# A change to a kernel

A Trainium2 kernel in raw Bass. Each change is traced through the code before it is run; then its result is given, and at the end why.

## The inputs

From the reference program:

~~~python
D_MODEL = 1024
BATCH = 1
SEQ = 256
DEPTH = 1
MIX_WIDTH = D_MODEL
RWKV_WIDTH = MIX_WIDTH // 2
POOL_WIDTH = MIX_WIDTH - RWKV_WIDTH
HEAD_SIZE = 64
N_HEADS = RWKV_WIDTH // HEAD_SIZE
D_DECAY_LORA = max(32, int(round(1.8 * RWKV_WIDTH ** 0.5 / 32)) * 32)
D_AAA_LORA = max(32, int(round(1.8 * RWKV_WIDTH ** 0.5 / 32)) * 32)
D_GATE_LORA = max(32, int(round(0.6 * RWKV_WIDTH ** 0.8 / 32)) * 32)
POOL_WINDOWS = (2, 4, 8, 16)
N_POOL_GROUPS = len(POOL_WINDOWS)
POOL_GROUP = POOL_WIDTH // N_POOL_GROUPS
D_FF = 256 * ((8 * D_MODEL // 3 + 255) // 256)
SPLIT_SIZES = (RWKV_WIDTH, RWKV_WIDTH, RWKV_WIDTH, D_DECAY_LORA, D_AAA_LORA, D_GATE_LORA, POOL_WIDTH)
RWKV_COLS = sum(SPLIT_SIZES[:6])
IN_COLS = sum(SPLIT_SIZES)
RMS_EPS = 1e-6
GN_EPS = 64e-5
L2_EPS = 1e-12
MIX_WIDTH_2 = D_MODEL
HEAD_DIM = 64
SWA_Q_HEADS = 8
SWA_KV_HEADS = 2
SWA_GROUP = SWA_Q_HEADS // SWA_KV_HEADS
WINDOW = 128
BLOCK = 128
DIFF_HEADS = 4
DIFF_VDIM = 2 * HEAD_DIM
Q_BLOCK = 128
def setup_inputs(seed=0):
    out = dict(first_inputs(seed))
    for name, value in second_inputs(seed + 1).items():
        if name != "x":
            out[name + "_2"] = value
    return out
def setup_inputs(seed=0):
    import zlib
    import numpy as np
    out = dict(_drawn_inputs(seed))
    spreads = {}
    factors = {'w_lora_up': 5.965,
     'a0': 3.165,
     'ln_b': 2.758,
     'g_mix_2': 3.094,
     'sinks_2': 8.0,
     'g_diff_2': 5.406,
     'g_cross_2': 8.0,
     'g_mem_2': 8.0,
     'g_mlp_2': 9.703,
     'g_final_2': 7.953}
    for name, (base, spread) in spreads.items():
        noise = np.random.default_rng([zlib.crc32(name.encode()), seed]).standard_normal(out[name].shape)
        drawn = base * np.exp(spread * noise) if base else spread * noise
        out[name] = __import__('jax').numpy.asarray(drawn.astype(out[name].dtype))
    for name, factor in factors.items():
        out[name] = (out[name] * factor).astype(out[name].dtype)
    return out
~~~

## The kernel

This version passes the check below. Parts that the changes do not touch are left out, as marked.

~~~python
import math
from contextlib import ExitStack
import numpy as np
import concourse.bass as bass
from concourse import mybir
F32 = mybir.dt.float32
F32R = mybir.dt.float32r
I32 = mybir.dt.int32
ALU = mybir.AluOpType
ACT = mybir.ActivationFunctionType
AX_X = mybir.AxisListType.X
P = 128
D = 1024
T = 256
NT = T // P
KC = D // P
RW = 512
NF = RW // P
FF = 2816
FC = FF // P
# ... lines 21 to 35 left out
RING = 6
LEAD = 4
B_FFN1 = 0
B_WIN = B_FFN1 + 3 * FC
N_WIN = 18
B_WOUT = B_WIN + N_WIN
# ... lines 42 to 46 left out
B_WOUT2 = B_WIN2 + N_WIN2
B_CQ = B_WOUT2 + KC
B_CO = B_CQ + KC
# ... lines 50 to 60 left out
N_VEC = _at
# ... lines 62 to 102 left out
def build(nc, t, out):
    ctx = ExitStack()
    with ctx:
        def sb(name, shape, dt=F32):
            return ctx.enter_context(nc.sbuf_tensor(name, shape, dt))
# ... lines 108 to 110 left out
        X = sb("X", [P, NT, D])
        XT = sb("XT", [P, KC, 2 * T], F32R)
        H = sb("H", [P, 3, 2 * T], F32R)
        CON = sb("CON", [P, N_CONST])
        VEC = sb("VEC", [P, P])
# ... lines 116 to 121 left out
        PS = [ctx.enter_context(nc.psum_tensor(f"ps{i}", [P, 512], F32)) for i in range(8)]
# ... lines 123 to 129 left out
        def con(name, rows=P):
            a, n = CONST_COLS[name]
            return CON[0:rows, a:a + n]
        def vec(name, i=0):
            c = VEC_ROWS[name] + i
            return VEC[:, c:c + 1]
        ident = con("ident")
        DIAG = ar(0, NT, P)
        GL, GS, SG, UL, US, HS = (ar(2048 + 768 * k, 3, T) for k in range(6))
# ... lines 139 to 144 left out
        SS, MS, RR = SMALL[:, 328:330], SMALL[:, 332:334], SMALL[:, 334:336]
        RFAC = SMALL[:, 380:382]
        RMEM = SMALL[:, 382:384]
# ... lines 148 to 177 left out
        PP = ar(EX + 2852, NF, PAD + T)
        PB = [ar(EX + 1312, NF, PAD + T), ar(1024 * 10, NF - 1, PAD + T)]
# ... lines 180 to 237 left out
        def sems(names):
            return [ctx.enter_context(nc.semaphore(n)) for n in names.split()]
        unit_used, quarter_used, hi_ready, lo_ready = \
            sems("unit_used quarter_used hi_ready lo_ready")
# ... lines 242 to 244 left out
        vec_tp, vec_ready, ss, rms, xn, tp, xt_hi = \
            sems("vec_tp vec_ready ss rms xn tp xt_hi")
        xt_ready, x_upd, rrb_mm, rrb_ready, fac_ready = \
            sems("xt_ready x_upd rrb_mm rrb_ready fac_ready")
        g_low, g_raw, g_sum, silu, u_low, u_sum, h_val, h_hi, h_ready = \
            sems("g_low g_raw g_sum silu u_low u_sum h_val h_hi h_ready")
# ... lines 251 to 264 left out
        mean_mm, gd_ready, var_mm, gn_inv, gn_mm, gn_std, bias_ready, gain_ready, y_val, y_hi, yt_ready = \
            sems("mean_mm gd_ready var_mm gn_inv gn_mm gn_std bias_ready gain_ready y_val y_hi yt_ready")
# ... lines 267 to 277 left out
        x_in = [ctx.enter_context(nc.semaphore(f"x_in{i}")) for i in range(NT)]
# ... lines 279 to 289 left out
        NTP = {"ffn1": 0, "mix": 1, "ffn2": 2, "mem": 3, "mix2": 4, "cross": 5, "mlp": 6}
        UPD = {"mix": 1, "ffn2": 2, "mix2": 4, "cross": 5, "mlp": 6}
        RRB_N = {"ffn1": 1, "mix": 2, "ffn2": 3, "mem": 4, "mix2": 5}
# ... lines 293 to 295 left out
                ("diff", 0, [0, 2, 4, 6]), ("diff", 0, [1, 3, 5, 7])]
        BLOCKS = [[(j, m, kb) for m in range(2) for kb in range(2)] for j in range(4)] + \
                 [[(j, m, 0) for m in range(4)] for j in (4, 5)] + \
                 [[(j, m, kb) for m in range(2) for kb in range(2)] for j in (6, 8)] + \
# ... lines 300 to 306 stand in the diff
        ORDER = list(range(6, 12)) + list(range(6))
        GROUPS = [6, 7, 8, 0, 1, 2, 3, 4, 5]
        BLOCK_AT = {b: (g, i) for g, bs in enumerate(BLOCKS) for i, b in enumerate(bs)}
        @block.sync
        def _(sp):
            def load(n, dn, src):
                if n >= RAW:
                    sp.wait_ge(lo_ready, n - RAW + 1 + dn)
                dst = raw[:, n % RAW, :]
                if len(src.shape) == 3:
                    dst = dst.rearrange("p (c n) -> p c n", c=src.shape[1])
                sp.dma_start(dst, src).then_inc(raw_full[n % RAW], 16)
            def cols(name, lo=None):
                v = t[name][0].rearrange("(c p) n -> p c n", p=P)
                return v[:, :, lo:lo + P] if lo is not None else v
            def rows(name):
                return t[name][0].rearrange("(j p) n -> p j n", p=P)
            sp.dma_start(CON[:, 0:N_FIRST], t["consts"][:, 0:N_FIRST]).then_inc(const_in, 16)
            sp.dma_start(FIRST, t["ffn1_norm"][0].rearrange("(a b) -> a b", b=P)).then_inc(first_in, 16)
            for tt in range(NT):
                sp.dma_start(X[:, tt, :], t["x"][0, tt * P:(tt + 1) * P, :]).then_inc(x_in[tt], 16)
            for n in range(RAW):
                load(n, 0, cols(("ffn1_w_gate", "ffn1_w_up")[n % 2], (n // 2) * P))
            def load_ffn(b, pre, first):
                g, u, d = pre + "_w_gate", pre + "_w_up", pre + "_w_down"
# ... lines 332 to 338 stand in the diff
                            if m == 0:
                                src = cols(u)[:, :, bass.ds(i * (2 * P) + (k + 1) * P, P)]
                            elif m == 1:
                                src = rows(d)[:, bass.ds(i * 2 + k, 1), :]
# ... lines 343 to 351 stand in the diff
            for i, c in enumerate((4, 5, 6, 7, 0, 1, 2, 3)):
                load(B_WOUT + i, 0, rows("w_out")[:, c:c + 1, :])
            load_ffn(B_FFN2, "ffn2", False)
            sp.wait_ge(x_upd, 4 * 2)
            sp.dma_start(GFIN, t["final_norm"].rearrange("(a n) -> a n", a=1).broadcast_to([P,
                D])).then_inc(gain_in, 16)
            sp.dma_start(MEMX, t["mem_2"][0].rearrange("(a p) n -> p a n", p=P)).then_inc(mem_in, 16)
            for i in range(N_CKV):
                load(B_CKV + i, 0, cols("w_ckv_2", i * P))
            for i in range(N_WIN2):
                load(B_WIN2 + i, 0, cols("w_in_2", i * P))
# ... lines 363 to 369 left out
            up, down = cols("w_up_2"), rows("w_down_2")
# ... lines 371 to 377 left out
            sp.wait_ge(x_upd, 4 * 5)
            sp.dma_start(GFIN, t["g_final_2"].rearrange("(a n) -> a n", a=1).broadcast_to([P,
                D])).then_inc(gain_in, 16)
            for tt in range(NT):
                sp.wait_ge(x_upd, 4 * 8 - 2 + 2 * tt)
                sp.dma_start(out[0, tt * P:(tt + 1) * P, :], X[:, tt, :]).then_inc(out_done, 16)
            sp.wait_ge(out_done, 32)
        @block.tensor
        def _(pe):
            def mm(o, st, mv, start=True, stop=True):
                return pe.matmul(o, st, mv, start=start, stop=stop, skip_group_check=True)
            def a_unit(n, dn, bank, after=None):
# ... lines 390 to 397 stand in the diff
                last.then_inc(unit_used, 1)
            def a_unit_summed(n, bank, after=None):
# ... lines 400 to 407 stand in the diff
                    last = mm(bank[:, 0:T], wlo[:, s, cs], XT[:, c, 0:T], start=False, stop=(c == KC - 1))
                last.then_inc(unit_used, 1)
            def row_scale(bank, q):
                if q == 1:
                    pe.wait_ge(warm_set, 2)
                pe.wait_ge(xn, q)
                mm(bank[:, 0:T], ONES, DIAG.rearrange("p a b -> p (a b)")).then_inc(rrb_mm, 1)
            def b_half(n, dn, act, tt, start=False, stop=False):
                pe.wait_ge(lo_ready, n + 1 + dn)
                s = n % RING
                hi = act[:, tt * P:(tt + 1) * P]
                lo = act[:, T + tt * P:T + (tt + 1) * P]
                for st, wt, a, z in ((hi, whi, start, False), (hi, wlo, False, False), (lo, whi, False, stop)):
                    for h in range(2):
                        last = mm(PS[2 * tt + h][:, :], st, wt[:, s, 512 * h:512 * h + 512], start=a, stop=z)
                if tt == NT - 1:
                    last.then_inc(unit_used, 1)
                return last
            def b_unit(n, dn, act, start=False):
                for tt in range(NT):
                    b_half(n, dn, act, tt, start)
            def b_banks(n, act, tt, quarters):
                pe.wait_ge(lo_ready, n + 1)
                s = n % RING
                hi = act[:, tt * P:(tt + 1) * P]
                lo = act[:, T + tt * P:T + (tt + 1) * P]
                for h in range(2):
                    ws = slice(512 * h, 512 * h + 512)
                    bank = PS[2 * tt + h]
                    mm(bank[:, :], hi, whi[:, s, ws], start=False, stop=False)
                    mm(bank[:, :], hi, wlo[:, s, ws], start=False, stop=False)
                    last = mm(bank[:, :], lo, whi[:, s, ws], start=False, stop=True)
                    if h < quarters:
                        last.then_inc(quarter_used, 1)
                return last
# ... lines 443 to 465 stand in the diff
                    if J + j >= 2:
                        pe.wait_ge(h_ready, J + j - 1 + dj)
                    a_unit(b + n, dn, PS[4 + j % 2], after)
                    a_unit(b + n + 1, dn, PS[6 + j % 2])
                def down(j, n, dn=0, dj=0, **k):
                    pe.wait_ge(h_ready, J + j + 1 + dj)
                    b_unit(b + n, dn, H[:, j % 2, :], **k)
                gate_up(0, 0, after=("ffn1", "ffn2")[f])
                row_scale(PS[0], RRB_N[("ffn1", "ffn2")[f]])
# ... lines 475 to 496 stand in the diff
                    pe.wait_ge(lora_act, 4)
                    if f >= 2:
                        pe.wait_ge(sa_done, f - 1)
# ... lines 500 to 506 left out
                for i in range(N_WIN):
# ... lines 508 to 512 left out
                    if i == 4:
                        pe.wait_ge(rrb_ready, RRB_N["mix"])
# ... lines 515 to 571 left out
                def tiles(p):
# ... lines 573 to 669 left out
                def fill_in():
                    nonlocal fill
                    n, tt = fill // 2, fill % 2
                    pe.wait_ge(yt_ready, max(n + 1, 2 * tt + 2))
# ... lines 674 to 744 left out
                deviations(1)
                for c in range(4):
                    pe.wait_ge(yt_ready, 4 + 1)
                    if c < 3:
# ... lines 749 to 760 stand in the diff
                    k = i - KC
                    if k >= 2:
                        pe.wait_ge(ct_ev, k - 1)
                    for tt in range(NT):
                        last = pe.transpose(PS[6 + i % 2][:, tt * P:(tt + 1) * P], CTM[:, i % 2, tt * P:(tt + 1) * P],
                                            ident)
                    last.then_inc(ct_mm, 1)
                for i in range(N_CKV):
                    if i == 2:
                        pe.wait_ge(x_upd, 4 * 3)
                    if i >= 4:
                        pe.wait_ge(c_sum, i - 3)
                    a_unit(B_CKV + i, 0, PS[Q_BANKS[i % 4]], None if i else "mem")
                    if i == 1:
                        row_scale(PS[6], RRB_N["mem"])
                    if i == 8:
                        pe.wait_ge(rrb_ready, RRB_N["mem"])
                        row_scale(PS[6], RRB_N["mix2"])
                    if i - 1 == KC:
                        pe.wait_ge(rrb_ready, RRB_N["mix2"])
                    if i - 1 >= KC:
# ... lines 782 to 788 stand in the diff
                        if i >= 4:
                            pe.wait_ge(q_sum, i - 3)
                        a_unit(B_WIN2 + i, 0, PS[Q_BANKS[i % 4]], None if i else "mix2")
                    k = i - 1
# ... lines 793 to 795 left out
                    if k == 5 or k >= 14:
                        if n_vt >= 2:
                            pe.wait_ge(vt_ev, n_vt - 1)
                        for tt in range(NT):
                            last = pe.transpose(PS[7 - 4 * (n_vt % 2)][:, tt * P:(tt + 1) * P], QKV[:, k, tt * P:(tt + 1) * P], ident)
# ... lines 801 to 877 left out
                for n in range(NT):
                    pe.wait_ge(od_norm, n + 1)
                for b in range(2):
                    for h in (2 * b, 2 * b + 1):
                        for n in range(NT):
# ... lines 883 to 896 stand in the diff
                    a_unit(B_CQ + i, 0, PS[C_BANKS[i % 4]], None if i else "cross")
                    if i == 0:
                        pe.wait_ge(x_upd, 4 * 5)
                for j in range(4):
# ... lines 901 to 909 left out
                for h in range(4):
                    pe.wait_ge(cp_ready, 3 + h // 2)
                    for kb in range(2):
                        for n in range(NT):
# ... lines 914 to 917 left out
                for h in range(4):
                    pe.wait_ge(pt_ev, 9 + h + 1)
                    for d in range(2):
                        for kb in range(2):
                            last = mm(PS[4 + h][:, d * T:(d + 1) * T], CVT[:, kb, h * 2 * P + d * P:h * 2 * P + (d + 1) * P],
# ... lines 923 to 934 stand in the diff
                        pe.wait_ge(r_ready, j - 2 + dj)
                    a_unit(B_MLP + n, dn, PS[4 + j % 3], after)
                def down(j, n, dn=0, dj=0, **k):
                    pe.wait_ge(r_ready, j + 1 + dj)
                    b_unit(B_MLP + n, dn, H[:, j % 3, :], **k)
                up(0, 0, after="mlp")
                up(1, 1)
                down(0, 2, start=True)
                up(2, 3)
                down(1, 4)
                up(3, 5)
                down(2, 6)
                with pe.Fori(0, 9) as i:
                    for k in range(3):
                        up(4 + k, 7 + 2 * k, i * 6, i * 3)
                        down(3 + k, 8 + 2 * k, i * 6, i * 3)
                up(31, 61)
                down(30, 62)
                pe.wait_ge(r_ready, FC2)
                b_last(B_MLP + 63, H[:, 31 % 3, :])
            pe.wait_ge(const_in, 16)
# ... lines 956 to 973 stand in the diff
        def _(act):
            def split_hi(n, i=None):
                c = 16 * (n // RAW + 1)
                act.wait_ge(raw_full[n % RAW], c if i is None else i * (16 * RING // RAW) + c)
                if n >= RING:
                    act.wait_ge(unit_used, n - RING + 1 if i is None else i * RING + (n - RING + 1))
                act.activation(whi[:, n % RING, :], raw[:, n % RAW, :], ACT.Copy).then_inc(hi_ready, 1)
            splits = Count()
            def split_to(n):
                while splits.n < min(n, N_UNITS):
                    split_hi(splits.n)
                    splits.next()
            def norm_sums(q, src, upd, tiles=range(NT)):
                if q and 0 in tiles:
                    act.activation(SMALL[:, 346 + q:347 + q], con("eps"), ACT.Sqrt)
                for tt in tiles:
                    if upd:
                        act.wait_ge(x_upd, 4 * (upd - 1) + 2 * tt + 2)
                    if q == 0:
                        act.wait_ge(x_in[tt], 16)
                    if q + tt:
                        act.wait_ge(ss, 2 * q + tt)
                    act.activation(SQJ, src[:, tt, :], ACT.Square, accum_out=SS[:, tt:tt + 1]).then_inc(ss, 1)
                    act.wait_ge(ss, 2 * q + tt + 1)
                    act.activation(MS[:, tt:tt + 1], SS[:, tt:tt + 1], ACT.Sqrt, scale=1.0 / D,
                                   bias=con("eps" if q in RMS_NORMS else "eps_block")).then_inc(rms, 1)
            def row_scale(dst, bank, q):
# ... lines 1001 to 1021 stand in the diff
                            split_hi(n, i)
                            if i is None:
                                splits.n = n + 1
                    if j < FC - 1:
                        next_split(0)
                    act.wait_ge(unit_used, b + n_gate + 1 + dn)
                    if J + j >= 2:
                        act.wait_ge(g_raw, J + j - 1 + dj)
                    act.activation(GL[:, q, :], PS[4 + q][:, T:2 * T], ACT.Copy).then_inc(g_low, 1)
                    if j < FC - 1:
                        next_split(1)
                    if j == 0:
                        if f == 0:
                            act.activation(SMALL[:, 356:357], con("eps"), ACT.Silu)
                        row_scale(RRB_FFN, PS[0], RRB_N[("ffn1", "ffn2")[f]])
                    act.wait_ge(unit_used, b + n_up + 1 + dn)
                    if J + j >= 2:
                        act.wait_ge(u_sum, J + j - 1 + dj)
                    act.activation(UL[:, q, :], PS[6 + q][:, T:2 * T], ACT.Copy).then_inc(u_low, 1)
                    act.wait_ge(g_sum, J + j + 1 + dj)
                    if J + j >= 2:
# ... lines 1043 to 1051 stand in the diff
                        next_split(0)
                        next_split(1)
                if f:
                    act.activation(SMALL[:, 357:358], con("eps"), ACT.Silu)
                split_to(b + LEAD)
                chunk(0)
                chunk(1)
                with act.Fori(0, 9) as i:
# ... lines 1060 to 1071 left out
            def low(i, n, bank, dst, sem_low, sem_sum, base=0):
                split_to(n + LEAD + 1)
                act.wait_ge(unit_used, n + 1)
                if base + i >= 2:
                    act.wait_ge(sem_sum, base + i - 1)
                act.activation(dst[:, i % 2, :], bank[:, T:2 * T], ACT.Copy).then_inc(sem_low, 1)
            def mix():
                def lerp(k):
# ... lines 1080 to 1083 left out
                    act.activation(WDF[:, k % 2, :], WRAW[:, k % 2, 0:T], ACT.Copy, scale=mu).then_inc(w_lerp, 1)
                def lora(f):
                    wa, gate = PS[6 - 6 * (f % 2)], PS[7 - 6 * (f % 2)]
                    act.wait_ge(lora_mm, 2 * f + 1)
                    act.activation(SW[:, f, :], wa[:, 0:T], ACT.Sigmoid, bias=vec("w0", f)).then_inc(sw_done, 1)
                    act.activation(AA[:, f, :], wa[:, T:2 * T], ACT.Sigmoid, bias=vec("a0", f)).then_inc(sa_done, 1)
                    act.wait_ge(lora_mm, 2 * f + 2)
                    act.activation(GG[:, f, :], gate[:, 0:T], ACT.Copy).then_inc(sg_done, 1)
                def key(f):
                    act.wait_ge(w_mix, 2 + f + 1)
                    act.activation(SQ[:, f, :], PK[:, f, :], ACT.Square, scale=vec("k_k", f)).then_inc(sq_ready, 1)
                    act.activation(KK[:, f, :], PK[:, f, :], ACT.Copy, scale=vec("k_k", f)).then_inc(ec_base, 1)
# ... lines 1096 to 1101 left out
                for i in range(N_WIN):
# ... lines 1103 to 1105 left out
                    if i == 2:
# ... lines 1107 to 1109 left out
                        act.activation(LW[32:64, :], LBUF[32:64, 0, :], ACT.Copy).then_inc(lora_act, 1)
# ... lines 1111 to 1117 left out
                    if i == 13:
                        act.wait_ge(cc_ready, NF)
                        act.wait_ge(ssq_mm, 1)
                        act.activation(IP[:, :, :], CC[:, :, :], ACT.Exp, scale=-LN_DECAY).then_inc(dec_done, 1)
                    if i == 14:
                        act.wait_ge(ec_ready, NF + 1)
                        act.activation(EC[:, :, :], EC[:, :, :], ACT.Exp, scale=LN_DECAY).then_inc(dec_done, 1)
                        act.activation(CC[:, :, :], CC[:, :, :], ACT.Exp, scale=LN_DECAY).then_inc(dec_done, 1)
                        act.activation(FAC, FAC, ACT.Exp, scale=LN_DECAY).then_inc(dec_done, 1)
                    if i == 15:
                        act.wait_ge(nrm_turn, 1)
                        act.activation(MXR, PS[7][0:8, 0:T], ACT.Copy).then_inc(nrm_inv, 1)
                def to_tokens(b):
                    act.wait_ge(tok_mm, b + 1)
                    dst = (VTOK[:, 0, :], VTOK[:, 1, :], BTOK, KTOK)[b]
                    act.activation(dst, PS[2 + b % 2][:, :], ACT.Copy).then_inc(tok_ev, 1)
# ... lines 1134 to 1141 left out
                def first(n):
                    f = F_ORDER[n]
                    act.wait_ge(x1_mm, n + 1)
                    act.activation(XY[:, f, 0:T], PS[2 * f][:, 0:T], ACT.Copy).then_inc(x1_ev, 1)
                def outer(n):
                    f = F_ORDER[n]
                    act.wait_ge(mm_mm, n + 1)
                    for hh in range(2):
                        act.activation(MM[:, f, hh, :, :], four(PS[2 * f + hh][:, :]), ACT.Copy).then_inc(mm_ev, 1)
                def merged(k, p):
                    act.wait_ge(xy_mm, 2 * (k - 1) + p + 1)
                    for f in PAIRS[p]:
                        if k < 5:
                            act.activation(XY[:, f, :], PS[2 * f + 1][:, :], ACT.Copy).then_inc(xy_ev, 1)
                        else:
                            act.activation(YZ[f // 2][TOP, 4 * (f % 2):4 * (f % 2) + 4, TOP],
                                           four(PS[2 * f + 1][TOP, T:2 * T]), ACT.Copy)
                            act.activation(XY[TOP, f, 0:T], PS[2 * f + 1][TOP, 0:T], ACT.Copy).then_inc(xy_ev, 1)
                def sixth(p):
                    act.wait_ge(t6_mm, p + 1)
                    act.activation(TP[BOTTOM, p::2, :], PS[4 + 2 * p][BOTTOM, :].rearrange("p (a b) -> p a b", a=2),
                                   ACT.Copy).then_inc(t6_ev, 1)
                def pooling(k):
                    act.wait_ge(pool_mm, k + 1)
                    for g in (2 * k, 2 * k + 1):
                        act.activation(XT[:, 4 + g, 0:T], PS[2 * k][:, (g % 2) * T:(g % 2 + 1) * T], ACT.Copy,
                                       scale=vec("pool_scale", g)).then_inc(pool_hi, 1)
                def rest_of(c):
                    act.wait_ge(s_r_mm, c + 1)
                    act.activation(RU[c][:, 0, :], PS[4][:, :], ACT.Copy).then_inc(s_r_ev, 1)
# ... lines 1172 to 1212 left out
                def outward(c):
                    act.wait_ge(s_y_mm, c + 1)
                    act.activation(YO[:, :, c * P:(c + 1) * P], four(PS[7][:, :]), ACT.Copy).then_inc(s_y_ev, 1)
# ... lines 1216 to 1237 left out
            def attention():
# ... lines 1239 to 1253 left out
                for i in range(N_WIN2 + 1):
# ... lines 1255 to 1260 left out
                    if k == 5 or k >= 14:
                        act.wait_ge(vt_mm, n_vt + 1)
                        for tt in range(NT):
                            ins = act.activation(VT2[:, tt, n_vt * P:(n_vt + 1) * P],
                                                 PS[7 - 4 * (n_vt % 2)][:, tt * P:(tt + 1) * P], ACT.Copy,
                                                 scale=RR[:, tt:tt + 1])
# ... lines 1267 to 1305 left out
                act.activation(ODS, ODS, ACT.Sqrt, scale=1.0 / P, bias=con("eps_block")).then_inc(od_std, 1)
# ... lines 1307 to 1311 left out
                for h in range(4):
                    act.wait_ge(odt_mm, h // 2 + 1)
                    ins = act.activation(XT[:, 4 + h, 0:T], PS[4 + h // 2][:, (h % 2) * T:(h % 2 + 1) * T], ACT.Copy,
                        scale=GD8)
# ... lines 1316 to 1319 left out
            def value(i):
                k = i - KC
                act.wait_ge(ct_mm, k + 1)
                for tt in range(NT):
                    ins = act.activation(CVT[:, tt, k * P:(k + 1) * P], PS[6 + i % 2][:, tt * P:(tt + 1) * P], ACT.Copy,
                                         scale=RMEM[:, tt:tt + 1])
                ins.then_inc(ct_ev, 1)
            def cross():
# ... lines 1328 to 1342 left out
                for h in range(4):
                    act.wait_ge(pt_mm, 9 + h + 1)
                    act.activation(CPT[:, h, :], PS[4 + h][:, :], ACT.Copy).then_inc(pt_ev, 1)
# ... lines 1346 to 1353 left out
            def mlp():
                def chunk(j, i=None):
# ... lines 1356 to 1361 left out
                    act.wait_ge(unit_used, B_MLP + max(0, 2 * j - 1) + 1 + dn)
                    if j >= 3:
                        act.wait_ge(r_sum, j - 2 + dj)
                    act.activation(UL[:, q, :], PS[4 + q][:, T:2 * T], ACT.Copy).then_inc(r_low, 1)
                    act.wait_ge(h_val, 2 * FC + j + 1 + dj)
                    if j >= 3:
                        act.wait_ge(unit_used, B_MLP + 2 * (j - 3) + 2 + 1 + dn)
                    act.activation(H[:, q, 0:T], HS[:, q, :], ACT.Copy).then_inc(r_hi, 1)
# ... lines 1370 to 1387 left out
            act.wait_ge(vec_ready, 1)
# ... lines 1389 to 1393 left out
            act.wait_ge(vec_ready, 2)
# ... lines 1395 to 1409 left out
        def _(dve):
            own = Count()
            add, sub, mul, mx, mn = ALU.add, ALU.subtract, ALU.mult, ALU.max, ALU.min
            def split_lo(n, i=None):
                dve.wait_ge(hi_ready, n + 1 if i is None else i * RING + (n + 1))
                if n >= RING:
                    dve.wait_ge(unit_used, n - RING + 1 if i is None else i * RING + (n - RING + 1))
# ... lines 1417 to 1419 left out
            def split_to(n):
                while splits.n < min(n, N_UNITS):
                    split_lo(splits.n)
                    splits.next()
            def norm_in_place(q, tiles=range(NT)):
                for tt in tiles:
# ... lines 1426 to 1428 left out
                    for h in range(2):
                        xs, hs = X[:, tt, 512 * h:512 * h + 512], slice(512 * h, 512 * h + 512)
                        dve.scalar_tensor_tensor(xs, xs, RR[:, tt:tt + 1], GFIN[:, hs], mul, mul).then_inc(x_upd, 1)
            def norm_scale(q, factor=None, nth=None, squared=False, rr=RR):
                dve.wait_ge(rms, 2 * q + 2)
                if nth:
                    dve.wait_ge(rrb_mm, nth - 1)
# ... lines 1436 to 1441 left out
                if nth:
                    for tt in range(NT):
                        ins = dve.tensor_scalar(DIAG[:, tt, :], ident, rr[:, tt:tt + 1], None, mul)
# ... lines 1445 to 1448 left out
            def rest(c, ps, scale=None):
                hi = XT[:, c, 0:T].bitcast(F32)
                if scale is None:
# ... lines 1452 to 1468 stand in the diff
                        dve.wait_ge(unit_used, end)
                    tt = k // 2
                    xs = X[:, tt, (k % 2) * 512:(k % 2 + 1) * 512]
                    if scale:
                        dve.scalar_tensor_tensor(xs, PS[k][:, :], RFAC[:, tt:tt + 1], xs, mul, add).then_inc(x_upd, 1)
                    else:
                        dve.tensor_tensor(xs, PS[k][:, :], xs, add).then_inc(x_upd, 1)
# ... lines 1476 to 1490 left out
            def position_part(part):
# ... lines 1492 to 1502 left out
                else:
# ... lines 1504 to 1513 left out
                    dve.tensor_scalar(GD8, vec("g_diff_2"), 1.0 - LAM_INIT, None, mul).then_inc(own_dve, own.next())
            def ffn(b, f):
                J = FC * f
                def chunk(j, i=None):
# ... lines 1518 to 1527 left out
                    dve.wait_ge(g_low, J + j + 1 + dj)
                    if J + j >= 2:
                        dve.wait_ge(silu, J + j - 1 + dj)
                    dve.tensor_tensor(GS[:, q, :], PS[4 + q][:, 0:T], GL[:, q, :], add).then_inc(g_raw, 1)
                    dve.wait_ge(g_raw, J + j + 1 + dj)
                    if j == 0:
                        dve.wait_ge(rrb_ready, RRB_N[("ffn1", "ffn2")[f]])
                    dve.tensor_tensor(GS[:, q, :], GS[:, q, :], RRB_FFN, mul).then_inc(g_sum, 1)
                    if j < FC - 1:
                        next_split(1)
                    dve.wait_ge(u_low, J + j + 1 + dj)
                    dve.tensor_tensor(US[:, q, :], PS[6 + q][:, 0:T], UL[:, q, :], add).then_inc(u_sum, 1)
                    dve.wait_ge(u_sum, J + j + 1 + dj)
                    dve.wait_ge(silu, J + j + 1 + dj)
# ... lines 1542 to 1552 stand in the diff
                chunk(0)
                chunk(1)
                with dve.Fori(0, 8) as i:
                    for k in range(2):
# ... lines 1557 to 1561 left out
                chunk(19)
                if f:
                    position_part(2)
                chunk(20)
# ... lines 1566 to 1574 stand in the diff
                update_x(2 * f + 1, b + 66, f + 1)
            def mix():
                CC8 = CC.rearrange("p f (c s) -> p (f c) s", c=2)
                ka, mu = VEC_ROWS["k_a"], VEC_ROWS["mu_shift"]
                dve.tensor_scalar(OMK, VEC[:, ka:ka + NF], -1.0, 1.0, mul, add).then_inc(omk_ready, 1)
                dve.tensor_scalar(OMM, VEC[:, mu:mu + 14], -1.0, 1.0, mul, add).then_inc(own_dve, own.next())
# ... lines 1581 to 1613 left out
                for i in range(N_WIN):
                    split_to(min(B_WIN + i + LEAD + 1, B_WOUT))
                    dve.wait_ge(unit_used, B_WIN + i + 1)
                    if i == 0:
                        dve.wait_ge(rrb_ready, RRB_N["mix"])
# ... lines 1619 to 1664 left out
                def window_sum(k):
                    n, first = 1 << k, k - k % 2
                    dst = PB[k % 2][:, first:, 2 * n - 1:]
                    if k == 0:
                        src = PP
                    else:
                        src = PB[1 - k % 2][:, k - (1 - k % 2):, :]
# ... lines 1672 to 1734 left out
                def pooling(k):
                    dve.wait_ge(pool_hi, 2 * k + 2)
                    for g in (2 * k, 2 * k + 1):
                        rest(4 + g, PS[2 * k][:, (g % 2) * T:(g % 2 + 1) * T], vec("pool_scale", g)).then_inc(yt_ready, 1)
# ... lines 1739 to 1793 left out
                def lower(c):
                    cs = slice(c * P, (c + 1) * P)
                    dve.wait_ge(y_hi, c + 1)
                    dve.tensor_tensor(XT[:, 0:4, T + c * P:T + (c + 1) * P], YO[:, :, cs], XT[:, 0:4, cs].bitcast(F32),
                                      sub).then_inc(yt_ready, 1)
# ... lines 1799 to 1807 left out
                split_to(B_WOUT + RING + 1)
                finish(0)
                centre(1)
                lower(0)
                split_to(B_WOUT + RING + 2)
# ... lines 1813 to 1821 stand in the diff
                for i in range(N_CKV):
                    split_to(B_CKV + i + LEAD + 1)
                    dve.wait_ge(c_low, i + 1)
                    k = i - KC
# ... lines 1826 to 1829 left out
                    if k < 0:
                        if i == 0:
                            dve.wait_ge(rrb_ready, RRB_N["mem"])
# ... lines 1833 to 1839 left out
                dve.wait_ge(rrb_ready, RRB_N["mix2"])
# ... lines 1841 to 1929 left out
                for c in range(4):
                    dve.wait_ge(o_hi, c // 2 + 1)
                    rest(c, PS[c // 2][:, (c % 2) * T:(c % 2 + 1) * T]).then_inc(yt_ready, 1)
                for h in range(4):
                    dve.wait_ge(o_hi, 2 + h // 2 + 1)
                    rest(4 + h, PS[4 + h // 2][:, (h % 2) * T:(h % 2 + 1) * T], GD8).then_inc(yt_ready, 1)
# ... lines 1936 to 1938 left out
            def cross():
# ... lines 1940 to 1970 left out
                for h in range(4):
                    dve.wait_ge(o_hi, 4 + h + 1)
                    for d in range(2):
                        rest(2 * h + d, PS[4 + h][:, d * T:(d + 1) * T]).then_inc(yt_ready, 1)
# ... lines 1975 to 1977 left out
            def mlp():
# ... lines 1979 to 2096 left out
~~~

## The check

Each version is built for the chip and then run in the instruction-level simulator with its race detector on. The run must end, and the outputs must be finite and agree with the reference within bounds. A version can fail by a data race, a semaphore race, a deadlock, NaN or inf, wrong values, a read of memory that it has not written, or a refusal by the build. The simulator fills memory that was never written with NaN and refuses most reads of bytes that still belong to an earlier tile.

## Change 1, to the kernel above

~~~diff
--- before.py
+++ after.py
@@ -300,7 +300,14 @@
                  [[(10, m, 0) for m in range(4)]]
         W_BANKS, Q_BANKS, C_BANKS = (4, 5, 2, 3), (4, 5, 0, 1), (4, 5, 6, 7)
         N_MIXED = NF + NT
-        MEM_BANKS, T_BANKS = (4, 6, 5, 7), (4, 5, 6, 7)
+        PAIR_BANKS = {"mem": (4, 6, 5, 7), "mix2": (4, 5, 6, 7)}
+        X_BANKS = ((4, 0), (5, 0), (6, 0), (7, 0), (0, 0), (1, 0), (0, T), (1, T))
+        def turned_x(name, c):
+            if name in PAIR_BANKS:
+                bank, at = PAIR_BANKS[name][c // 2], (c % 2) * T
+            else:
+                bank, at = X_BANKS[c]
+            return PS[bank][:, at:at + T]
         PAIRS = ((0, 2), (1, 3))
         F_ORDER = (0, 2, 1, 3)
         TOP, BOTTOM = slice(0, 64), slice(64, 128)
@@ -332,7 +339,7 @@
                 for n, src in ((0, cols(g, 0)), (1, cols(u, 0)), (2, cols(g, P))):
                     if not first:
                         load(b + n, 0, src)
-                with sp.Fori(0, 10) as i:
+                with sp.Fori(0, 9) as i:
                     for k in range(2):
                         for m in range(3):
                             q = 3 * k + m
@@ -343,9 +350,14 @@
                             else:
                                 src = cols(g)[:, :, bass.ds(i * (2 * P) + (k + 2) * P, P)]
                             load(b + 3 + q, i * 6, src)
-                load(b + 63, 0, cols(u, 21 * P))
-                load(b + 64, 0, rows(d)[:, 20:21, :])
-                load(b + 65, 0, rows(d)[:, 21:22, :])
+                load(b + 57, 0, cols(u, 19 * P))
+                load(b + 58, 0, rows(d)[:, 18:19, :])
+                load(b + 59, 0, cols(g, 20 * P))
+                load(b + 60, 0, cols(u, 20 * P))
+                load(b + 61, 0, cols(g, 21 * P))
+                load(b + 62, 0, cols(u, 21 * P))
+                for j in (19, 20, 21):
+                    load(b + 44 + j, 0, rows(d)[:, j:j + 1, :])
             load_ffn(B_FFN1, "ffn1", True)
             for i, c in enumerate(WIN_COLS):
                 load(B_WIN + i, 0, cols("w_in", c))
@@ -390,8 +402,8 @@
                 pe.wait_ge(lo_ready, n + 1 + dn)
                 s = n % RING
                 for c in range(KC):
-                    if after and c % 2 == 0:
-                        pe.wait_ge(xt_ready, 4 * NTP[after] + c // 2 + 1)
+                    if after:
+                        pe.wait_ge(xt_ready, KC * NTP[after] + c + 1)
                     cs = slice(c * P, (c + 1) * P)
                     mm(bank[:, :], whi[:, s, cs], XT[:, c, :], start=(c == 0), stop=False)
                     last = mm(bank[:, 0:T], wlo[:, s, cs], XT[:, c, 0:T], start=False, stop=(c == KC - 1))
@@ -400,8 +412,8 @@
                 pe.wait_ge(lo_ready, n + 1)
                 s = n % RING
                 for c in range(KC):
-                    if after and c % 2 == 0:
-                        pe.wait_ge(xt_ready, 4 * NTP[after] + c // 2 + 1)
+                    if after:
+                        pe.wait_ge(xt_ready, KC * NTP[after] + c + 1)
                     cs = slice(c * P, (c + 1) * P)
                     mm(bank[:, 0:T], whi[:, s, cs], XT[:, c, 0:T], start=(c == 0), stop=False)
                     mm(bank[:, 0:T], whi[:, s, cs], XT[:, c, T:2 * T], start=False, stop=False)
@@ -443,23 +455,37 @@
             def b_last(n, act):
                 b_banks(n, act, 0, 2)
                 b_banks(n, act, 1, 1).then_inc(unit_used, 1)
-            def norm_t(name, halves=range(2)):
+            def turn_x(name, tt):
+                for c in range(KC):
+                    if name == "ffn1":
+                        pe.wait_ge(x_in[tt], 16)
+                    else:
+                        pe.wait_ge(x_upd, 4 * (UPD[name] - 1) + 2 * tt + c // 4 + 1)
+                    ins = pe.transpose(turned_x(name, c)[:, tt * P:(tt + 1) * P], X[:, tt, c * P:(c + 1) * P], ident)
+                    if tt == NT - 1:
+                        ins.then_inc(tp, 1)
+            def last_two(n, acts, name):
+                b_half(n, 0, acts[0], 0)
+                b_banks(n + 1, acts[1], 0, 2)
+                b_half(n, 0, acts[0], 1)
+                if name:
+                    turn_x(name, 0)
+                b_banks(n + 1, acts[1], 1, 1).then_inc(unit_used, 1)
+                if name:
+                    turn_x(name, 1)
+            def turn_pairs(name, halves=range(2)):
                 src = MEMX if name == "mem" else X
-                banks = MEM_BANKS if name == "mem" else T_BANKS
                 for h in halves:
                     for tt in range(NT):
                         if name == "mem":
                             pe.wait_ge(mem_in, 16)
-                        elif name == "ffn1":
-                            pe.wait_ge(x_in[tt], 16)
                         else:
                             pe.wait_ge(x_upd, 4 * (UPD[name] - 1) + 2 * tt + h + 1)
-                        for b in (2 * h, 2 * h + 1):
-                            for c in (2 * b, 2 * b + 1):
-                                last = pe.transpose(PS[banks[b]][:, (c % 2) * T + tt * P:(c % 2) * T + (tt + 1) * P],
-                                                    src[:, tt, c * P:(c + 1) * P], ident)
+                        for c in range(4 * h, 4 * h + 4):
+                            ins = pe.transpose(turned_x(name, c)[:, tt * P:(tt + 1) * P], src[:, tt, c * P:(c + 1) * P],
+                                               ident)
                             if tt == NT - 1:
-                                last.then_inc(tp, 1)
+                                ins.then_inc(tp, 1)
             def ffn(b, f):
                 J = FC * f
                 def gate_up(j, n, dn=0, dj=0, after=None):
@@ -475,22 +501,33 @@
                 gate_up(1, 2)
                 pe.wait_ge(rrb_ready, RRB_N[("ffn1", "ffn2")[f]])
                 down(0, 4, start=True)
-                with pe.Fori(0, 10) as i:
+                with pe.Fori(0, 9) as i:
                     for k in range(2):
                         gate_up(2 + k, 5 + 3 * k, i * 6, i * 2)
                         down(1 + k, 7 + 3 * k, i * 6, i * 2)
-                if f == 0:
+                gate_up(20, 59)
+                gate_up(21, 61)
+                down(19, 63)
+                pe.wait_ge(h_ready, J + 21)
+                if f:
+                    turn_pairs("mem", [0])
+                b_half(b + 64, 0, H[:, 0, :], 0)
+                pe.wait_ge(h_ready, J + FC)
+                b_banks(b + 65, H[:, 2, :], 0, 2)
+                if f:
+                    turn_pairs("mem", [1])
+                else:
                     pe.wait_ge(table_in, 16 * 4)
                     pe.wait_ge(rows_in, 16 * 17)
-                    pe.wait_ge(h_ready, FC)
                     pe.transpose(PS[7][:, KC:N_VEC], ROWS[0:N_VEC - KC, :],
                                  ident[0:N_VEC - KC, 0:N_VEC - KC]).then_inc(vec_tp, 1)
-                if f:
-                    norm_t("mem", [0])
-                    pe.wait_ge(h_ready, 2 * FC)
-                    norm_t("mem", [1])
-                pe.wait_ge(h_ready, J + FC)
-                b_last(b + 65, H[:, 21 % 2, :])
+                b_half(b + 64, 0, H[:, 0, :], 1)
+                if f == 0:
+                    pe.wait_ge(vec_ready, 2)
+                    turn_x("mix", 0)
+                b_banks(b + 65, H[:, 2, :], 1, 1).then_inc(unit_used, 1)
+                if f == 0:
+                    turn_x("mix", 1)
             def mix():
                 def lora(f):
                     fs = slice(f * P, (f + 1) * P)
@@ -749,12 +786,12 @@
                         b_half(B_WOUT + 4 + c, 0, XT[:, c, :], 0)
                     else:
                         b_banks(B_WOUT + 4 + c, XT[:, c, :], 0, 2)
-                for c in range(4):
-                    pe.wait_ge(yt_ready, 4 + 2)
-                    if c < 3:
-                        b_half(B_WOUT + 4 + c, 0, XT[:, c, :], 1)
-                    else:
-                        b_banks(B_WOUT + 4 + c, XT[:, c, :], 1, 1).then_inc(unit_used, 1)
+                pe.wait_ge(yt_ready, 4 + 2)
+                for c in range(3):
+                    b_half(B_WOUT + 4 + c, 0, XT[:, c, :], 1)
+                turn_x("ffn2", 0)
+                b_banks(B_WOUT + 7, XT[:, 3, :], 1, 1).then_inc(unit_used, 1)
+                turn_x("ffn2", 1)
             def attention():
                 def turn_value(i):
                     pe.wait_ge(c_sum, i + 1)
@@ -782,7 +819,7 @@
                         turn_value(i - 1)
                 turn_value(N_CKV - 1)
                 pe.wait_ge(ct_ev, KC)
-                norm_t("mix2")
+                turn_pairs("mix2")
                 n_rope = n_vt = 0
                 for i in range(N_WIN2 + 1):
                     if i < N_WIN2:
@@ -883,14 +920,12 @@
                             last = pe.transpose(PS[4 + b][:, (h % 2) * T + n * P:(h % 2) * T + (n + 1) * P],
                                                 ODN[:, n, h * P:(h + 1) * P], ident)
                     last.then_inc(odt_mm, 1)
-                for c in range(KC):
+                for c in range(KC - 2):
                     pe.wait_ge(yt_ready, N_MIXED + max(4, c + 1))
-                    if c < KC - 1:
-                        b_unit(B_WOUT2 + c, 0, XT[:, c, :], start=(c == 0))
-                    else:
-                        b_last(B_WOUT2 + c, XT[:, c, :])
+                    b_unit(B_WOUT2 + c, 0, XT[:, c, :], start=(c == 0))
+                pe.wait_ge(yt_ready, N_MIXED + KC)
+                last_two(B_WOUT2 + KC - 2, [XT[:, c, :] for c in (KC - 2, KC - 1)], "cross")
             def cross():
-                norm_t("cross")
                 for i in range(KC):
                     if i >= 4:
                         pe.wait_ge(c_sum, N_CKV + i - 3)
@@ -923,12 +958,11 @@
                                       CPT[:, h, kb * T:(kb + 1) * T], start=(kb == 0), stop=(kb == 1))
                     last.then_inc(pv_mm, 1)
                 pe.wait_ge(sc_exp, 12 + 4)
-                for c in range(KC):
+                for c in range(KC - 2):
                     pe.wait_ge(yt_ready, N_MIXED + KC + c + 1)
-                    if c < KC - 1:
-                        b_unit(B_CO + c, 0, XT[:, c, :], start=(c == 0))
-                    else:
-                        b_last(B_CO + c, XT[:, c, :])
+                    b_unit(B_CO + c, 0, XT[:, c, :], start=(c == 0))
+                pe.wait_ge(yt_ready, N_MIXED + 2 * KC)
+                last_two(B_CO + KC - 2, [XT[:, c, :] for c in (KC - 2, KC - 1)], "mlp")
             def mlp():
                 def up(j, n, dn=0, dj=0, after=None):
                     if j >= 3:
@@ -956,18 +990,15 @@
             pe.wait_ge(first_in, 16)
             pe.transpose(PS[7][:, 0:KC], FIRST, ident[0:KC, 0:KC]).then_inc(vec_tp, 1)
             pe.wait_ge(vec_ready, 1)
-            norm_t("ffn1")
+            turn_x("ffn1", 0)
+            turn_x("ffn1", 1)
             ffn(B_FFN1, 0)
-            pe.wait_ge(vec_ready, 2)
-            norm_t("mix")
             pe.wait_ge(x_upd, 4 * 1)
             mix()
-            norm_t("ffn2")
             pe.wait_ge(x_upd, 4 * 2)
             ffn(B_FFN2, 1)
             attention()
             cross()
-            norm_t("mlp")
             pe.wait_ge(x_upd, 4 * 6)
             mlp()
         @block.scalar
@@ -1001,21 +1032,22 @@
                 act.wait_ge(rrb_mm, q)
                 act.activation(dst, bank[:, 0:T], ACT.Copy).then_inc(rrb_ready, 1)
             def norm_hi(name, gain):
-                q = NTP[name]
-                for b in range(4):
-                    act.wait_ge(tp, 4 * q + b + 1)
-                    for c in (2 * b, 2 * b + 1):
-                        bank = PS[(MEM_BANKS if name == "mem" else T_BANKS)[b]]
-                        ins = act.activation(XT[:, c, 0:T], bank[:, (c % 2) * T:(c % 2 + 1) * T], ACT.Copy,
-                            scale=vec(gain, c))
-                        if c % 2:
-                            ins.then_inc(xt_hi, 1)
+                q = KC * NTP[name]
+                for c in range(KC):
+                    if name in PAIR_BANKS:
+                        act.wait_ge(tp, q + c - c % 2 + 2)
+                    else:
+                        act.wait_ge(tp, q + (c + 1 if c < 4 else 7 + c % 2))
+                        if c >= 6:
+                            act.wait_ge(xt_ready, q + c - 1)
+                    act.activation(XT[:, c, 0:T], turned_x(name, c), ACT.Copy, scale=vec(gain, c)).then_inc(xt_hi, 1)
             def ffn(b, f):
                 J = FC * f
                 def chunk(j, i=None):
                     dj, dn = (0, 0) if i is None else (i * 2, i * 6)
                     q = j % 2
-                    n_gate, n_up = (0, 1) if j == 0 else (3 * j - 1, 3 * j)
+                    n_gate, n_up = (0, 1) if j == 0 else (61, 62) if j == 21 else (3 * j - 1, 3 * j)
+                    slot = 2 if j == 21 else q
                     def next_split(k):
                         n = b + 3 * j + 4 + k
                         if n < N_UNITS:
@@ -1043,9 +1075,9 @@
                         act.wait_ge(h_val, J + j - 1 + dj)
                     act.activation(SG[:, q, :], GS[:, q, :], ACT.Silu).then_inc(silu, 1)
                     act.wait_ge(h_val, J + j + 1 + dj)
-                    if j >= 2:
+                    if 2 <= j < 21:
                         act.wait_ge(unit_used, b + 3 * (j - 2) + 4 + 1 + dn)
-                    act.activation(H[:, q, 0:T], HS[:, q, :], ACT.Copy).then_inc(h_hi, 1)
+                    act.activation(H[:, slot, 0:T], HS[:, q, :], ACT.Copy).then_inc(h_hi, 1)
                     if j < FC - 1:
                         next_split(2)
                     else:
@@ -1452,17 +1484,14 @@
                     return dve.tensor_tensor(XT[:, c, T:2 * T], ps, hi, sub)
                 return dve.scalar_tensor_tensor(XT[:, c, T:2 * T], ps, scale, hi, mul, sub)
             def norm_lo(name, gain):
-                q = NTP[name]
-                for b in range(4):
-                    dve.wait_ge(xt_hi, 4 * q + b + 1)
-                    for c in (2 * b, 2 * b + 1):
-                        bank = PS[(MEM_BANKS if name == "mem" else T_BANKS)[b]]
-                        ins = rest(c, bank[:, (c % 2) * T:(c % 2 + 1) * T], vec(gain, c))
-                    ins.then_inc(xt_ready, 1)
-            def update_x(nth, end, scale=0):
+                q = KC * NTP[name]
+                for c in range(KC):
+                    dve.wait_ge(xt_hi, q + (c - c % 2 + 2 if name in PAIR_BANKS else c + 1))
+                    rest(c, turned_x(name, c), vec(gain, c)).then_inc(xt_ready, 1)
+            def update_x(nth, end, scale=0, tiles=range(NT)):
                 if scale:
                     dve.wait_ge(fac_ready, scale)
-                for k in range(4):
+                for k in range(2 * tiles[0], 2 * tiles[-1] + 2):
                     if k < 3:
                         dve.wait_ge(quarter_used, 3 * (nth - 1) + k + 1)
                     else:
@@ -1542,11 +1571,15 @@
                     dve.tensor_tensor(HS[:, q, :], SG[:, q, :], US[:, q, :], mul).then_inc(h_val, 1)
                     dve.wait_ge(h_val, J + j + 1 + dj)
                     dve.wait_ge(h_hi, J + j + 1 + dj)
-                    dve.tensor_tensor(H[:, q, T:2 * T], HS[:, q, :], H[:, q, 0:T].bitcast(F32),
+                    slot = 2 if j == 21 else q
+                    dve.tensor_tensor(H[:, slot, T:2 * T], HS[:, q, :], H[:, slot, 0:T].bitcast(F32),
                         sub).then_inc(h_ready, 1)
                     if j < FC - 1:
                         next_split(2)
                     else:
+                        if f == 0:
+                            dve.wait_ge(vec_tp, 2)
+                            dve.tensor_copy(VEC[:, KC:N_VEC], PS[7][:, KC:N_VEC]).then_inc(vec_ready, 1)
                         next_split(0)
                         next_split(1)
                 split_to(b + LEAD)
@@ -1566,9 +1599,6 @@
                 if f:
                     position_part(3)
                 chunk(21)
-                if f == 0:
-                    dve.wait_ge(vec_tp, 2)
-                    dve.tensor_copy(VEC[:, KC:N_VEC], PS[7][:, KC:N_VEC]).then_inc(vec_ready, 1)
                 if f:
                     split_to(B_CKV + LEAD)
                     norm_lo("mem", "g_mem_2")
@@ -1813,9 +1843,10 @@
                 invert(1)
                 finish(1)
                 lower(1)
-                for c in range(2, LEAD + 1 + KC - RING - 1):
-                    split_to(B_WOUT + RING + c + 1)
-                update_x(2, B_WOUT + KC)
+                split_to(B_WOUT + RING + 4)
+                update_x(2, B_WOUT + KC, tiles=[0])
+                split_to(B_WOUT + LEAD + KC)
+                update_x(2, B_WOUT + KC, tiles=[1])
             def attention():
                 norm_scale(3, nth=RRB_N["mem"], rr=RMEM)
                 dve.wait_ge(gain_in, 16)
~~~

### Trace

1. Hunks in diff order.
- 300: `PAIR_BANKS`, `X_BANKS`, `turned_x`. "mem" and "mix2" keep two chunks per bank; the others use PS[4..7] and two halves each of PS[0], PS[1].
- 332/343: SP loop 10 to 9 trips, tail loads b+57..b+65 reordered.
- 390/400: `a_unit` and `a_unit_summed` wait on `xt_ready` per chunk.
- 443: `turn_x`, `last_two`, `turn_pairs`; `tp` becomes 8 per norm.
- 475: PE FFN tail; H slots 1, 0, 2; VEC transpose in PS[7].
- 749, 883, 923, 956: turns moved into the projection tails; 782: `turn_pairs("mix2")` in place of `norm_t("mix2")`.
- 1001/1043: ACT `norm_hi`, `n_gate`/`n_up` and H slot for j = 21.
- 1452/1542/1566: DVE `norm_lo`, `update_x(tiles)`, slot 2, VEC copy moved.
- 1813: mix update divided by tile.

2. FFN unit numbers. SP's last loop trip, i=8, k=1, loads b+54=u18, b+55=d17, b+56=g19 by `b + 3 + q` with offset 48 (q=3..5 give 54..56). The tail is 57=u19, 58=d18, 59=g20, 60=u20, 61=g21, 62=u21, 63..65=d19..d21. PE at i=8, k=1 runs `gate_up(19)` on 56, 57 and `down(18)` on 58, then 59/60, 61/62, 63, 64, 65. First trip: `gate_up(2)` on 5, 6 and `down(1)` on 7, loaded as g2, u2, d1. Middle trip i=4, k=0: `gate_up(10)` on 29, 30 and `down(9)` on 31, where SP loads q=2 (g10), q=3 (u10), q=4 (d9) as 29, 30, 31. The numbers match.

3. Can the splits deadlock the tail? Chunk 20's `next_split(0)` is n=b+64 and waits `unit_used` b+59, reached by down(18). Its next two wait b+60 and b+61, reached by units 59 and 60. Chunk 21's closing splits b+67 and b+68 wait b+62 and b+63, reached by units 61 and 62. PE's `down(19)` needs h_ready J+20, which chunk 19 gives. None depends on a later PE step.

4. H slots. Chunk 20 writes slot 0 after `unit_used` b+3*18+5 = b+59, so unit 58 has read it. Chunk 21 writes slot 2, inside `H = sb("H", [P, 3, 2 * T], F32R)`, which earlier FFN chunks do not use; down(19) may still read slot 1. In ffn2 the earlier slot 2 readers belong to ffn1, whose unit 65 precedes every B_FFN2 `unit_used` wait. DVE writes the low half after `h_hi`. No conflict.

5. The two last FFN units. `b_half(b+64, ..., 0)` gives no increment; tile 1 gives `unit_used`. `b_banks(..., 0, 2)` gives two quarter counts and `(…, 1, 1)` one, the three per update that `3 * (nth - 1) + k + 1` asks for. The final `then_inc(unit_used, 1)` gives b+66. With f=0, DVE copies VEC after `vec_tp` 2, which PE issues before waiting for `vec_ready` 2, so no cycle is seen there.

6. Does `turn_x` overwrite live accumulators? In "mix", c=4 first writes PS[0], after x_upd 2 for tile 0. Both DVE reads, of PS[0] and PS[1], are then complete. c=3 writes PS[7] after `vec_ready` 2. Tile 1 accumulators are PS[2] and PS[3], outside `X_BANKS`. The cross and mlp calls use the same counts with UPD 5 and 6.

7. ACT and DVE on `X_BANKS`. Chunks 4 and 6 share PS[0]. ACT reads c=4 only after tp q+7, when c=6's final turn is complete. ACT c=6 waits xt_ready q+5, so DVE has finished c=4; c=7 waits q+6. For c<4 each chunk has its own bank, and xt_hi q+c+1 orders ACT before DVE. No bank collision follows there.

8. Mix tail. `update_x(2, ..., tiles=[0])` needs quarters 4 and 5, issued before PE's tile 1 work. `split_to(B_WOUT + RING + 4)` ends at n=B_WOUT+9 and needs unit_used B_WOUT+4, given by the first four units. `turn_x("ffn2", 0)` waits x_upd 5 and 6, delivered by that tile update. Some ACT and DVE lines there are left out; the printed ones show no cycle.

9. The new per-chunk wait against the first projection's bank. For "mix" and "ffn2" (bank 4 holds c=0 alone), and likewise cross and mlp, `xt_ready` q+1 releases PS[4] with no other chunk in it. Does this also hold where `PAIR_BANKS` is used? `turned_x("mix2", 0)` is PS[4][:, 0:256] and `turned_x("mix2", 1)` is PS[4][:, 256:512].

10. DVE: `rest(c, turned_x(name, c), vec(gain, c)).then_inc(xt_ready, 1)`. With q=8*4=32, chunk 0 raises xt_ready to 33; the next instruction, chunk 1, still reads PS[4][:, 256:512] and raises it to 34. PE after `turn_pairs("mix2")` goes to `a_unit(B_WIN2 + i, 0, PS[Q_BANKS[i % 4]], None if i else "mix2")` with i=0, bank PS[4]. At c=0 its wait is `KC * NTP[after] + c + 1` = 33. Then `mm(bank[:, :], whi[:, s, cs], XT[:, c, :], start=(c == 0), stop=False)` writes all 512 columns of PS[4].

11. Could another wait order DVE's chunk 1 read before that write? `lo_ready` for B_WIN2 concerns a weight split, not `rest(1)`; as a unit prefetched with LEAD it is expected earlier. The wait for 34 is met only at c=1, after the overwriting matmul. The removed `c % 2 == 0` wait covered a pair because the old increment came after both chunks. Now nothing printed orders the read. The Trainium skill's PSUM page says a TensorE write and a VectorE read in one bank and quadrant at once is a collision, disjoint columns included; here the bytes overlap as well.

12. "mem" has the same form and comes sooner: q=24, chunks 0 and 1 in PS[4], and `a_unit(B_CKV, 0, PS[4], "mem")` waits 25 before writing PS[4]. PE first runs the b+64 and b+65 tile 1 matmuls, so in time DVE may finish chunk 1, yet no semaphore relates them. At "mix2" PE may already be waiting at 33, so the accesses can meet directly.

13. The FFN reorder, slot 2, the X bank reuse and the tail counts hold where printed. The deciding fault is the early release of the paired PS[4] in `a_unit` for "mem" and "mix2". It is unordered on every schedule and would also damage chunk 1's low part, but the race detector should report the conflicting access before values are compared. A data race on PSUM is the forecast.

Verdict before the run: it fails with a data race (chance of passing: 4 in 100).

### Result

The version failed with a data race.

~~~text
PsumBankConflict: PSUM bank conflict (core 0): PE WRITE(ps4) and the earlier DVE READ(ps4) both use PSUM bank 4, partitions 0-31, and nothing orders them: the earlier instruction is DVE instruction #628 and engine PE is only synchronized with DVE instructions through #627.
Prior Instruction I-6903 : DVE TensorScalarPtr wait:S[xt_hi]>=26 out=[dt.float32r@XT_set+768:[[4096, 128], [1, 256]]] in=[dt.float32@ps4_set+256:[[512, 128], [1, 256]], dt.float32@VEC_set+41:[[128, 128], [1, 1]], dt.float32@XT_set+512:[[4096, 128], [1, 256]]] op0=AluOpType.mult reverse0=False op1=AluOpType.subtract reverse1=False apply_transpose=False is_tensor_scalar_addr=False is_scalar_tensor_tensor=True is_tensor_tensor_scan=False negate_second_output=False  update:S[xt_ready]++1
Current Instruction I-2737 :  PE Matmult wait:S[xt_ready]>=25 out=[dt.float32@ps4_set:[[512, 128], [1, 512]]] in=[dt.float32r@XT_set:[[4096, 128], [1, 512]], dt.float32r@whi_set+2048:[[6144, 128], [1, 128]]] start_tensor_calc=True stop_tensor_calc=False tile_size=(128, 128) tile_position=(0, 0) 
~~~

## Trying a fix

Step 12, with steps 9 to 11, found this fault. The matmul's `xt_ready` 25 is 24 + c + 1 at c = 0, in "mem". DVE #628 reads `ps4_set+256`, chunk 1. PE must wait for both chunks of a paired bank; restoring that in `a_unit` also cures "mix2".

~~~diff
--- before.py
+++ after.py
@@ -404,5 +404,5 @@
                 for c in range(KC):
                     if after:
-                        pe.wait_ge(xt_ready, KC * NTP[after] + c + 1)
+                        pe.wait_ge(xt_ready, KC * NTP[after] + (c - c % 2 + 2 if after in PAIR_BANKS else c + 1))
                     cs = slice(c * P, (c + 1) * P)
                     mm(bank[:, :], whi[:, s, cs], XT[:, c, :], start=(c == 0), stop=False)
~~~

PE now waits for 26 before its first PS[4] write in "mem" and for 34 in "mix2", so both DVE reads precede it. DVE reaches these counts without that matmul, so no cycle arises. Each norm still totals eight increments, and the waits of the other norms stay per chunk. The risk is a second fault behind this one, in the left-out lines that meet the moved turns and the divided update; the printed orders there hold. Chance of passing: 85 in 100.

The patched version passed the check.

The pass confirms that the patched wait orders the paired PS[4] reads before PE's write; the patched version was not run on a chip. It cures the fault. "mem" and "mix2" give up their per-chunk release, and the waits at c = 2, 4 and 6 are wider than PS[4] needs. `a_unit_summed` keeps the narrow wait; no printed call gives it a paired norm, but one that did would need the same mend.

## Why change 1 failed

The deciding rule, from the checker and the Trainium skill's PSUM page, is that accesses by two engines to one bank and quadrant must be ordered. Before the change one increment followed both chunks of a pair, so `4 * NTP[after] + c // 2 + 1` covered both reads. On a chip an overlap raises `PSUM_COLLISION`, and a write that lands first replaces the data that chunk 1 needs.

The trace in hindsight. The forecast before the run was right, and steps 9 to 12 decided it. Step 11 rests partly on a guess: `lo_ready` for B_WIN2 is "expected earlier", and the lines that would show it are left out. For "mem" the printed code is firmer, as DVE runs `split_to(B_CKV + LEAD)` before `norm_lo("mem", "g_mem_2")`. Step 8 also leans on left-out ACT and DVE lines. The failing run stopped at "mem", so the "mix2" fault was not reached; in the patched version its first wait is 34 in place of 33. The passing run supports steps 2 to 8 in the simulator only.

To carry over. When a semaphore goes from one increment per pair to one per chunk, check each waiter that then overwrites the source bank: if two chunks share a PSUM bank, the waits before its first write to that bank must cover the reads of both.
